# A change to a kernel

A Trainium2 kernel in raw Bass. Each change is traced through the code before it is run; then its result is given, and at the end why.

## The inputs

From the reference program:

~~~python
D_MODEL = 1024
BATCH = 1
SEQ = 256
DEPTH = 4
CHUNK = 64
N_MIXERS = 3
HEAD_DIM = 64
N_HEADS = D_MODEL // HEAD_DIM
D_FF = -(-8 * D_MODEL // (3 * 256)) * 256
RMS_EPS = 1e-6
ROPE_THETA = 10000.0
RW_DECAY_LORA = max(32, int(round(1.8 * D_MODEL ** 0.5 / 32)) * 32)
RW_AAA_LORA = max(32, int(round(1.8 * D_MODEL ** 0.5 / 32)) * 32)
RW_MV_LORA = max(32, int(round(1.3 * D_MODEL ** 0.5 / 32)) * 32)
RW_GATE_LORA = max(32, int(round(0.6 * D_MODEL ** 0.8 / 32)) * 32)
RW_GN_EPS = HEAD_DIM * 1e-5
SB_QBLOCK = 128
DS_TOPK_MAX = 256
DS_IDX_HEADS = 8
DS_IDX_DIM = 64
DS_QBLOCK = CHUNK
DS_IN_WIDTH = 3 * D_MODEL + DS_IDX_HEADS * DS_IDX_DIM + DS_IDX_DIM + DS_IDX_HEADS
N_RWKV = (DEPTH + 2) // 3
N_SB = (DEPTH + 1) // 3
N_DSA = DEPTH // 3
DEPTH_2 = 2
H_NA = 4
H_DIL = 6
H_GQ = 6
H_GKV = 2
NA_W = H_NA * HEAD_DIM
DIL_W = H_DIL * HEAD_DIM
GQ_W = H_GQ * HEAD_DIM
GKV_W = H_GKV * HEAD_DIM
D_MIX = NA_W + DIL_W + GQ_W
GRID_W = 64
NA_KH_MAX = 8
NA_KW = 16
def setup_inputs(seed=0):
    out = dict(first_inputs(seed))
    for name, value in second_inputs(seed + 1).items():
        if name != "x":
            out[name + "_2"] = value
    return out
def setup_inputs(seed=0):
    import zlib
    import numpy as np
    out = dict(_drawn_inputs(seed))
    spreads = {}
    factors = {'norm_ffn': 2.986,
     'rw_w1': 8.0,
     'rw_w2': 8.0,
     'rw_v0': 45.346,
     'rw_v1': 17.867,
     'rw_k_k': 4.075,
     'rw_ln_w': 5.504,
     'ds_q_norm': 8.0,
     'ds_k_norm': 8.0,
     'q_norm_g_2': 4.538,
     'k_norm_g_2': 4.429,
     'out_norm_g_2': 2.856,
     'norm2_g_2': 3.694,
     'conv_b_2': 5.477,
     'rw_v2': 6.867,
     'rpb_2': 3.196}
    for name, (base, spread) in spreads.items():
        noise = np.random.default_rng([zlib.crc32(name.encode()), seed]).standard_normal(out[name].shape)
        drawn = base * np.exp(spread * noise) if base else spread * noise
        out[name] = jnp.asarray(drawn.astype(out[name].dtype))
    for name, factor in factors.items():
        out[name] = (out[name] * factor).astype(out[name].dtype)
    return out
~~~

## The kernel

This version passes the check below. Parts that the changes do not touch are left out, as marked.

~~~python
import numpy as np
import concourse.bass as bass
from concourse import mybir
from contextlib import ExitStack, contextmanager
D, S, P = 1024, 256, 128
KT = D // P
NT = S // P
NH, HD = 16, 64
F_FF = 2816
FT = F_FF // P
CH = 64
N_SEL, IDX_HEADS = 64, 8
# ... lines 13 to 36 left out
for _n, _w in ([(f"mix_g{i}", KT) for i in range(6)] + [(f"ffn_g{i}", KT) for i in range(6)]
# ... lines 38 to 41 left out
               + [(f"conv{i}", 4 * FT) for i in range(2)]):
# ... lines 43 to 48 left out
class Steps:
    def __init__(self, eng, sem):
        self.eng, self.sem, self.n, self.off = eng, sem, 0, 0
    def did(self, ins):
        ins.then_inc(self.sem, 1)
        self.n += 1
    def settle(self):
        self.eng.wait_ge(self.sem, self.off + self.n)
    @contextmanager
    def repeat(self, count, per, first=0):
        with self.eng.Fori(first, first + count) as i:
            before, self.off = self.n, i * per - first * per
# ... lines 61 to 80 left out
def plan_layers(layers):
    out, u, dn, proj, part, vt, heads, pairs = [], 0, 0, 4, 0, 0, 0, 0
    tiles = us = ropes = 0
    for kind, idx in layers:
        out.append(dict(kind=kind, idx=idx, u=u, us=us, d=dn, proj=proj, part=part, vt=vt, heads=heads, pairs=pairs,
# ... lines 86 to 88 left out
                        convs=sum(o["kind"] == "ffn" and o["idx"] >= 4 for o in out),
# ... lines 90 to 94 left out
        if kind == "ffn":
            dn += FT
# ... lines 97 to 106 left out
def build_program(nc, layers, x_in, wa, wd, tab_in, vec_in, na_in, out):
    f32 = mybir.dt.float32
    ALU, ACT, AX = mybir.AluOpType, mybir.ActivationFunctionType, mybir.AxisListType
    ds = bass.ds
    plan, n_units, n_downs = plan_layers(layers)
    PARTS = len(plan)
    ctx = ExitStack()
    with ctx:
        def sb(name, shape):
            return ctx.enter_context(nc.sbuf_tensor(name, shape, f32))
        xT = sb("xT", [P, KT, S])
        hT = sb("hT", [P, KT, S])
        sq = sb("sq", [P, KT, S])
        qkv = sb("qkv", [P, 32, S])
        vtok = sb("vtok", [P, NT, D])
        oT = sb("oT", [P, KT, S])
        end_oT = nc.sbuf_base
        ring_a = sb("ring_a", [P, 4, D])
        ring_d = sb("ring_d", [P, 2, D])
        tab = sb("tab_sb", [P, TAB_W])
        vec = sb("vec_sb", [P, VEC_W])
        planes = sb("planes", [P, 8, KT * S])
        end_planes = nc.sbuf_base
        v_first = sb("v_first", [P, KT, S])
        dec = sb("dec", [P, KT * S // CH, CH + 1])
        work = sb("work", [P, 8, S])
        end_work = nc.sbuf_base
        small = sb("small", [P, 64])
        f32r = mybir.dt.float32r
        PLANE = KT * S * 4
        def split(name, shape, offset):
            return nc.alloc_sbuf_tensor_at(name, shape, f32r, offset=offset)
        at_planes, at_vtok = end_planes - 8 * PLANE, end_oT - 2 * PLANE
        w_split = split("w_split", [P, 4, 2, D], at_planes)
        d_split = split("d_split", [P, 2, 2, D], at_planes + 4 * PLANE)
        act_split = split("act_split", [P, 2, 2, S], at_planes + 6 * PLANE)
        x_split = [split("h_split", [P, 2, KT, S], at_vtok),
                   split("x_split1", [P, 2, KT, S], at_planes + 4 * PLANE),
                   split("o_split", [P, 2, KT, S], at_planes + 6 * PLANE)]
        h_split = x_split[0]
        work_r = split("work_r", [P, 8, S], end_work - 8 * S * 4)
        rw_o_split = split("rw_o_split", [P, 2, KT, S], end_oT - 2 * PLANE - 32 * S * 4)
        def T(name):
            a, w = TAB[name]
            return tab[:, a:a + w]
        def V(name, k=None):
            a, w = VEC[name]
            return vec[:, a:a + w] if k is None else vec[:, ds(k + a, 1)] if not isinstance(k, int) \
                else vec[:, a + k:a + k + 1]
# ... lines 156 to 162 stand in the diff
        sems = {}
        for n in ("const_loaded tab_loaded x_loaded x_added sq_ready ssum_ready std_ready h_ready a_used d_used "
                  "silu_ready "
                  "act_ready conv_ready dve_step act_step proj_evac vtok_done vtok_ready stored "
                  "z_done zm_ready ln_ready sp_ready suffix_done lg_ready p_ready pv_done ot_evac "
                  "e_done cos_ready k_padded s_done sm_ready nmx_ready e_ready pn_ready t_done pt_ready "
                  "nr_in nr_mm nr_std qk_ready idx_mm idx_relu idx_added na_loaded "
                  "on_sq on_sum on_std on_ready "
                  "xx_ready xm_ready lora1_mm lora1_hi lora1_ready lora2_mm lora2_ready kk_sq kk_sum kk_std kk_inv kk_spread kk_done "
                  "cum_done dec_ready dec_edge k_done bb_done kb_done rq_done a_read ka_rest kf_ready v1_mm gate_hi gate_in gate_mm gate_ready v_scaled "
                  "v_final rk_ready rk_sum bonus_ready gain_ready tok_mm tok_ready score_mm score_ready gained_side lt_ready parts_done "
                  "lz_mm lx_mm q_ready xn_mm xn_ready xt_mm0 xt_mm1 xtn_ready0 xtn_ready1 "
                  "rhs_mm rhs_ready u_mm u_ready u_side st_mm st_ready y_mm y_read gn_sq gn_var gn_std "
                  "o_raw rw_hi "
                  "w_hi w_lo dn_hi dn_lo h_raw h_hi act_raw act_hi xm_raw xm_hi  o_hi o_ready "
                  "gu_low gu_ready down_done squared squares_summed first_summed out_done wi_mm wi_ready").split():
            sems[n] = ctx.enter_context(nc.semaphore(n))
        a_loaded = [ctx.enter_context(nc.semaphore(f"a_loaded{i}")) for i in range(4)]
        d_loaded = [ctx.enter_context(nc.semaphore(f"d_loaded{i}")) for i in range(2)]
        s = sems
        block = ctx.enter_context(nc.Block())
        def norm_bank(m):
            return B[6] if plan[m]["kind"] == "rwkv" else B[2]
        def inv_rms():
            return work[:, 7, :]
        d_last = split("d_last", [P, 2, D], at_planes + 7 * PLANE)
        act_last = split("act_last", [P, 2, S], at_planes + 6 * PLANE + 4 * S * 4)
        CHN = S // CH
        RW_ORDER = (1, 3, 4, 2, 5, 0)
        flat = planes[:, :, :].rearrange("p a b -> p (a b)")
        def part(q, at, width):
            a = 7168 * q + at
            return flat[:, a:a + width]
        PAIRS = CHN // 2
        LEVEL_AT = ((0, 2048, 4096, 5120, 6144), (1024, 3072, 0, 5120, 6144))
        def level_part(what, width):
            return [part(q, LEVEL_AT[q][what], width) for q in range(PAIRS)]
        def by_parity(t):
            return t.rearrange("p (e n d) -> p e n d", e=2, n=KT)
        scb, sck = [[by_parity(t) for t in level_part(what, 4096 // 2)] for what in range(2)]
        X_, XT_, Q_ = [level_part(what, KT * P) for what in (2, 3, 4)]
        u_ = [by_parity(t) for t in Q_]
        def stream(t, g):
            return t[:, 512 * g:512 * g + 512]
        def X_of(q, h, n, e):
            a = P * n + CH * e
# ... lines 209 to 228 left out
        kk_sums = work[:, 5:7, :].rearrange("p a b -> p (a b)")
        def rows64(a):
            return work[:, a:a + 2, :].rearrange("p a b -> p (a b)").rearrange("p (n d) -> p n d", n=KT)
# ... lines 232 to 246 left out
        def score_banks(a, i):
            b = (4, 6, 4, 6)[i] if a == 0 else (4, 4, 4, 6)[i]
            return banks[:, b:b + 2, :].rearrange("p e (n d) -> p e n d", n=4)
        def u_banks():
            return banks[:, 4:6, :].rearrange("p e (n d) -> p e n d", n=KT)
# ... lines 252 to 264 left out
        def rwkv_pe(pe, L, product):
            mm, u, r = nc.tensor.matmul, L["u"], L["rw"]
            def split_of(n):
                pe.wait_ge(s["w_lo"], L["us"] + n + 1)
                return w_split[:, (u + n) % 4, :, :]
# ... lines 270 to 281 left out
            def spread(n):
                q, a = 32 * (n % 4), TAB["head_back"][0]
                cols = slice(n // 4 * S, (n // 4 + 1) * S)
                return mm(B[n % 4][:, cols], tab[q:q + 32, a:a + P], kk_sums[q:q + 32, cols], start=True, stop=True)
            def key_highs(n, p):
                w, x, o = w_split[:, (u + n) % 4, :, :], x_split[0], B[4 + n][:, 0:S]
# ... lines 288 to 291 left out
            def key_lows(n, p):
                w, x, o = w_split[:, (u + n) % 4, :, :], x_split[0], B[4 + n][:, 0:S]
# ... lines 294 to 329 left out
            def decay_rate(n):
# ... lines 331 to 333 left out
                w2a2 = w_split[:, (u + 10) % 4, :, :]
# ... lines 335 to 357 left out
            for m in range(2, 8):
                one(10 + m, 8 + m, 3)
                if m == 4:
                    pe.wait_ge(s["kk_inv"], r + 1)
# ... lines 362 to 365 left out
            if L["idx"]:
# ... lines 367 to 381 left out
            def last_rows(n, start):
# ... lines 383 to 385 left out
                if L["idx"]:
                    last = three(B[2 + n % 2][:, 0:S], g2v2, slice(32, 64), c, work_r[:, 7, :], work_r[:, 6, :])
                return last
            def receptance_piece(n):
                r3, o, ks = w_split[:, (u + 25) % 4, :, :], B[7][:, 0:S], slice(n * P, (n + 1) * P)
# ... lines 391 to 437 left out
            if L["idx"]:
# ... lines 439 to 460 left out
            def blocks(first=0, count=KT):
                for n in range(first, first + count):
# ... lines 463 to 517 left out
            def right(c, first=True, second=True):
                b, half = eight(chain_bank(c, "r")[:, :]), half_of(c)
                if first:
# ... lines 521 to 633 left out
            def out_unit(k):
                pe.wait_ge(s["w_lo"], L["us"] + 30 + k + 1)
                pe.wait_ge(s["o_ready"], 8 * L["mixers"] + k + 1)
                w, x = w_split[:, (u + 30 + k) % 4, :, :], rw_o_split
# ... lines 638 to 706 left out
            right(1, first=False)
# ... lines 708 to 734 left out
            right(3, first=False)
# ... lines 736 to 744 left out
        def rwkv_act(act, L, A, hi, root_table, inverse_root, step):
            u, r, j = L["u"], L["rw"], L["idx"]
            def split(n):
                hi(L, n)
            def xm_hi(group, p):
# ... lines 750 to 755 left out
                    act.wait_ge(s["a_used"], u + 9)
                A(x_split[group % 3][:, 0, 2 * p:2 * p + 2, :], work[:, 2 * (p % 2):2 * (p % 2) + 2, :], ACT.Copy)\
                    .then_inc(s["xm_hi"], 1)
            def evac(n, k, row):
                act.wait_ge(s["a_used"], u + n + 1)
                return A(qkv[:, row, :], B[4 + k % 4][:, 0:S], ACT.Copy).then_inc(s["proj_evac"], 1)
            for p in range(4):
                xm_hi(0, p)
            split(3)
            for n in range(8):
                xm_hi(1 + n // 4, n % 4)
                if n < 7:
                    split(4 + n)
                act.wait_ge(s["a_used"], u + n + 1)
                A(extra[:, n, :], B[4 + n % 4][:, 0:S], ACT.Square, scale=V(f"k_k_{j}", n)).then_inc(s["kk_sq"], 1)
                evac(n, n, 8 + n)
            for p in range(3):
                xm_hi(3, p)
            act.wait_ge(s["lora1_mm"], r + 1)
            step.did(A(work[0:64, 4, :], B[0][0:64, 0:S], ACT.Tanh))
            act.wait_ge(s["a_used"], u + 9)
            step.did(A(work[64:128, 4, :], B[1][64:128, 0:S], ACT.Copy))
            step.settle()
            A(work_r[:, 7, :], work[:, 4, :], ACT.Copy).then_inc(s["lora1_hi"], 1)
            xm_hi(3, 3)
            split(11)
            split(12)
            def rates(n):
                b, cols = 2 * (n // 2 % 2), slice(n % 2 * S, (n % 2 + 1) * S)
                if n < 6:
                    act.wait_ge(s["lora2_mm"], 6 * r + 2 * (n // 2) + 2)
                else:
                    act.wait_ge(s["a_used"], u + 12)
                A(cum[:, n, :], B[b][:, cols], ACT.Sigmoid, bias=V(f"w0_{j}", n))
                A(qkv[:, n, :], B[b + 1][:, cols], ACT.Sigmoid, bias=V(f"a0_{j}", n)).then_inc(s["lora2_ready"], 1)
            def falling(h):
                act.wait_ge(s["cum_done"], 8 * r + 4 * h + 4)
                A(dec[:, 16 * h:16 * h + 16, 1:CH + 1], half_rows(cum, h), ACT.Exp, scale=-KAPPA)
            def rising(h):
                A(half_rows(cum, h), half_rows(cum, h), ACT.Exp, scale=KAPPA).then_inc(s["dec_ready"], 1)
            evac(9, 8, 16)
            split(13)
            for n in range(4):
                rates(n)
            xm_hi(4, 0)
            evac(11, 9, 17)
            for n in range(4, 8):
                rates(n)
            split(14)
            xm_hi(4, 1)
            for m in range(2, 8):
# ... lines 807 to 813 stand in the diff
                    step.settle()
                    A(kk_sums, kk_sums, ACT.Exp, scale=-0.5).then_inc(s["kk_inv"], 1)
                if m == 4 or (m == 6 and j):
                    falling(m // 2 - 2)
                if m == 5 or (m == 7 and j):
                    rising(m // 2 - 2)
            split(21)
            split(22)
            act.wait_ge(s["a_used"], u + 20)
            step.did(A(work[:, 5, :], B[1][:, 0:S], ACT.Sigmoid))
            step.did(A(work[0:32, 6, :], B[3][0:32, 0:S], ACT.Sigmoid))
            if j:
                step.did(A(work[32:64, 6, :], B[2][32:64, 0:S], ACT.Copy))
            step.settle()
            rows = 64 if j else 32
            A(work_r[:, 4, :], work[:, 5, :], ACT.Copy)
            A(work_r[0:rows, 7, :], work[0:rows, 6, :], ACT.Copy).then_inc(s["gate_hi"], 1)
            def evac_r(n):
                k = 16 + n
                act.wait_ge(s["a_used"], u + (20 if n < 3 else 22) + n + 1)
                A(hT[:, n, :], B[4 + k % 4][:, 0:S], ACT.Copy).then_inc(s["proj_evac"], 1)
            split(23)
            if j == 0:
                root_table()
            split(24)
            evac_r(0)
            split(25)
            evac_r(1)
            split(26)
            evac_r(2)
            def gates(n):
                p = n % 2
                if n < 7:
                    act.wait_ge(s["gate_mm"], 7 * r + n + 1)
                else:
                    act.wait_ge(s["a_used"], u + 25)
                if j:
                    if n == 0:
                        act.wait_ge(s["xm_ready"], 24 * r + 24)
                    if n >= 4:
                        act.wait_ge(s["v_scaled"], n - 3)
                    A(work[:, n % 4, :], B[2 + p][:, 0:S], ACT.Sigmoid, bias=V("v0_", n))
                A(gate[:, n, :], B[p][:, 0:S], ACT.Copy).then_inc(s["gate_ready"], 1)
            def second_decay(i):
                n = 4 + i % 4
                t = cum[:, n, :].rearrange("p (m t) -> p m t", t=CH)
                if i < 4:
                    act.wait_ge(s["cum_done"], 8 * r + n + 1)
                    A(dec[:, 4 * n:4 * n + 4, 1:CH + 1], t, ACT.Exp, scale=-KAPPA)
                else:
                    last = A(t, t, ACT.Exp, scale=KAPPA)
                    if i == 7:
                        last.then_inc(s["dec_ready"], 1)
            def key_factor(n):
                A(qkv[:, n, :], qkv[:, n, :], ACT.Identity, bias=small[:, 56 + n:57 + n], scale=V(f"k_a_{j}", n))\
# ... lines 869 to 873 left out
            for n in range(8):
# ... lines 875 to 877 left out
                first = 2 if j else 4
                if n == first:
                    act.wait_ge(s["a_read"], r + 1)
                    act.wait_ge(s["ka_rest"], r + 1)
                if n >= first:
                    key_factor(n - first)
            split(27)
            for n in range(8 - first, 8):
# ... lines 886 to 910 left out
            def copy_u(c):
                act.wait_ge(s["u_mm"], 4 * r + c + 1)
                A(u_[c // 2][half_of(c), 0, :, :], u_banks()[half_of(c), 0, :, :], ACT.Copy, scale=-1.0)\
# ... lines 914 to 927 left out
            def gain(n):
                A(extra[:, n, :], gate[:, n, :], ACT.Copy, scale=V(f"ln_w_{j}", n)).then_inc(s["gain_ready"], 1)
# ... lines 930 to 932 left out
            root_table()
# ... lines 934 to 986 left out
        def rwkv_dve(dve, L, v, step, lo, add_banks):
            r, j, u = L["rw"], L["idx"], L["u"]
            def scaled(h):
                step.settle()
# ... lines 991 to 1000 left out
            def mixed(group, p):
# ... lines 1002 to 1005 left out
                for k in (2 * p, 2 * p + 1):
                    if group == 0:
                        dve.wait_ge(s["xx_ready"], 2 * r + k // 4 + 1)
                    last = v.scalar_tensor_tensor(out=work[:, k % 4, :], in0=sq[:, k, :], scalar=vec[:, a + k:a + k + 1],
                                                  in1=hT[:, k, :], op0=ALU.mult, op1=ALU.add)
                last.then_inc(s["xm_raw"], 1)
            def mixed_low(group, p):
                dve.wait_ge(s["xm_hi"], 24 * r + 4 * group + p + 1)
                hi_, lo_ = [x_split[group % 3][:, q, 2 * p:2 * p + 2, :] for q in range(2)]
                v.tensor_tensor(lo_, work[:, 2 * (p % 2):2 * (p % 2) + 2, :], hi_.bitcast(f32), ALU.subtract)\
# ... lines 1016 to 1049 left out
            for p in range(1, 5):
                if p < 4:
                    mixed(3, p)
                if p == 2:
                    dve.wait_ge(s["kk_sum"], r + 1)
                    v.tensor_scalar(kk_sums, B[2][:, :], 1e-24, None, ALU.max).then_inc(s["kk_std"], 1)
                if p == 4:
                    dve.wait_ge(s["lora1_hi"], r + 1)
                    v.tensor_tensor(work_r[:, 4, :], work[:, 4, :], work_r[:, 7, :].bitcast(f32), ALU.subtract)\
# ... lines 1059 to 1082 left out
            if j:
                dve.wait_ge(s["proj_evac"], L["proj"] + 16)
                for h in range(2):
                    step.did(v.tensor_tensor(both_halves(v_first, h), both_halves(v_first, h), values(h), ALU.subtract))
            dve.wait_ge(s["gate_hi"], r + 1)
            v.tensor_tensor(work_r[:, 5, :], work[:, 5, :], work_r[:, 4, :].bitcast(f32), ALU.subtract)
            g = slice(0, 64 if j else 32)
            v.tensor_tensor(work_r[g, 6, :], work[g, 6, :], work_r[g, 7, :].bitcast(f32), ALU.subtract)\
# ... lines 1091 to 1097 left out
            def value_gate(n):
                dve.wait_ge(s["gate_ready"], 8 * r + n + 1)
                v.tensor_tensor(v_first[:, n, :], v_first[:, n, :], work[:, n % 4, :], ALU.mult)\
# ... lines 1101 to 1106 left out
            def decayed(h):
                step.did(v.tensor_tensor(rows(24, h), rows(24, h), dec[:, 16 * h:16 * h + 16, 0:CH], ALU.mult))
# ... lines 1109 to 1123 left out
            def edges():
                step.did(v.tensor_scalar(small[:, 0:32].unsqueeze(2), dec[:, :, CH:CH + 1], 1.0, None, ALU.mult))
# ... lines 1126 to 1130 left out
            for h in range(2):
                ins = v.tensor_tensor(half_rows(oT, h), rows(0, h), rows(24, h), ALU.mult)
                if h == 0:
                    step.did(ins)
            ins.then_inc(s["a_read"], 1)
            if j:
                step.settle()
                value_gate(0)
            low(26)
            step.settle()
# ... lines 1141 to 1216 left out
            def gated(n):
                dve.wait_ge(s["bonus_ready"], 4 * r + n // 2 + 1)
                step.did(v.scalar_tensor_tensor(out=hT[:, n, :], in0=hT[:, n, :], scalar=V(f"ln_b_{j}", n),
# ... lines 1220 to 1225 left out
            def normed(i):
# ... lines 1227 to 1229 left out
                step.did(v.tensor_tensor(oT[:, n, t], oT[:, n, t], squares_of(i)[:, n, :], ALU.mult))
                step.settle()
# ... lines 1232 to 1317 left out
        def root_(i):
            return work[:, i % 4, :]
# ... lines 1320 to 1357 left out
        def att_pe(pe, L, unit, norm):
# ... lines 1359 to 1362 left out
            def one(n):
# ... lines 1364 to 1372 left out
                unit(L, n, 0, unit_bank(n)[:, 0:S], h_split, ready=("h_ready", 8 * L["hs"]) if n == 0 else None)
# ... lines 1374 to 1476 left out
            def out_unit(k):
                pe.wait_ge(s["w_lo"], L["us"] + N + k + 1)
                pe.wait_ge(s["o_ready"], 8 * L["mixers"] + k + 1)
                w, x = w_split[:, (u + N + k) % 4, :, :], x_split[2]
# ... lines 1481 to 1586 left out
        def att_act(act, L, A, hi, root, step, inverse_root):
            kind, H = L["kind"], L["heads"]
            f, N, lag = FIRST[kind], PROJ[kind], LAG[kind]
            tiles, gain = L["tiles"] + (5 if kind == "dsa" else 0), f"gain{GAIN_OF[kind] + L['idx']}"
            def norm_rope_in(i):
# ... lines 1592 to 1596 left out
                A(gained_(i), qkv[:, row, :], ACT.Copy, scale=V(gain, row)).then_inc(s["nr_in"], 1)
# ... lines 1598 to 1603 left out
            def exps(t, e):
                h = 2 * t + e
                act.wait_ge(s["nmx_ready"], H + h + 1)
                for qt in range(NT):
                    k = 4 * (t % 2) + 2 * e + qt
                    p_ = probs(t, e)[:, keys_of(kind, qt)]
                    last = A(p_, p_, ACT.Exp, bias=small[:, 48 + k:49 + k],
# ... lines 1611 to 1625 left out
            def segment_root(seg):
# ... lines 1627 to 1630 left out
                inverse_root(work[:, 4 + seg % 2, :], sum_bank(seg), T("eps"), 1.0 / ((b - a) * P), s["on_std"])
# ... lines 1632 to 1640 left out
            def exp_abs(h):
# ... lines 1642 to 1644 left out
                step.did(A(soft_(h), logit_(h), ACT.Abs))
            def log(t):
                for h in (2 * t, 2 * t + 1):
                    exp_abs(h)
                step.settle()
                for h in (2 * t, 2 * t + 1):
                    step.did(A(soft_(h), soft_(h), ACT.Exp, scale=-1.0))
                step.settle()
                for h in (2 * t, 2 * t + 1):
                    A(soft_(h), soft_(h), ACT.Ln, bias=1.0).then_inc(s["ln_ready"], 1)
            def weights(h):
                act.wait_ge(s["lg_ready"], h + 1)
                A(logit_(h), logit_(h), ACT.Exp).then_inc(s["p_ready"], 1)
# ... lines 1658 to 1719 left out
        def att_dve(dve, L, v, step, lo, rms_inverse, add_banks):
# ... lines 1721 to 1733 left out
            def index_rope(n):
                dve.wait_ge(s["nr_mm"], L["tiles"] + n + 1)
                t1, x = work[:, 6, :], qkv[:, 28 - (5 - n) % 5, :]
                step.did(v.tensor_tensor(t1, norm_rope_bank(L, n)[:, S:2 * S], T("sin0"), ALU.mult))
                dve.wait_ge(s["cos_ready"], L["ropes"] + n + 1)
                step.settle()
                v.tensor_tensor(x, x, t1, ALU.add).then_inc(s["qk_ready"], 1)
                dve.wait_ge(s["qk_ready"], L["tiles"] + n + 1)
            def norm_rope(i):
                rope, row, t1 = rope_of(kind, i // 2), 8 * (i % 2) + i // 2, work[:, 6, :]
                x, dst = gained_(i), qkv[:, row, :]
                dve.wait_ge(s["nr_std"], H + i + 1)
                if rope:
                    step.did(v.tensor_tensor(t1, norm_rope_bank(L, tiles - L["tiles"] + i)[:, S:2 * S],
                                             T("sin" + rope), ALU.mult))
                    dve.wait_ge(s["cos_ready"], L["ropes"] + tiles - L["tiles"] + i + 1)
                    step.settle()
                    step.did(v.tensor_tensor(t1, x, t1, ALU.add))
                    step.settle()
# ... lines 1753 to 1768 left out
            def take_eight():
                for qt in range(NT):
                    step.did(v.max(top8[:, 8 * qt:8 * qt + 8], index_scores[:, keys_of("dsa", qt)]))
                step.settle()
                for qt in range(NT):
                    row = index_scores[:, keys_of("dsa", qt)]
                    step.did(v.match_replace(row, top8[:, 8 * qt:8 * qt + 8], row, TAKEN))
                step.settle()
# ... lines 1777 to 1807 left out
            def normed(h):
                dve.wait_ge(s["e_ready"], H + h + 1)
                r_ = small[:, 8 + 2 * (h % 2):10 + 2 * (h % 2)]
                step.did(v.reciprocal(r_, small[:, 32 + 2 * (h % 4):34 + 2 * (h % 4)]))
                step.settle()
# ... lines 1813 to 1821 left out
            def segment(seg):
                dve.wait_ge(s["on_std"], 3 * r + seg + 1)
                for n in range(*SEGMENTS[seg]):
                    dve.wait_ge(s["ot_evac"], 8 * r + n + 1)
                    v.scalar_tensor_tensor(out=qkv[:, n, :], in0=qkv[:, n, :], scalar=V(f"out_g{L['idx']}", n),
                                           in1=work[:, 4 + seg % 2, :], op0=ALU.mult, op1=ALU.mult)\
# ... lines 1828 to 1844 left out
            for n in range(pv_slot(L, 7) + 2):
# ... lines 1846 to 1904 left out
                if kind == "dsa":
# ... lines 1906 to 1911 left out
                    if n == 13:
                        step.did(v.tensor_scalar(index_scores, index_scores, TAKEN / 2, NEG, ALU.is_gt, ALU.mult))
                        step.settle()
# ... lines 1915 to 1918 left out
        def att_pool(pool, L):
# ... lines 1920 to 1926 left out
            if L["kind"] == "multi":
                pool.wait_ge(s["h_ready"], 8 * (L["hs"] + 1))
                pool.dma_start(hT[:, :, :].rearrange("p a b -> p (a b)"), na_in[L["idx"], :, :])\
# ... lines 1930 to 1933 left out
        def _(sp):
# ... lines 1935 to 1943 left out
            for L in plan:
                n_units_here = UNITS[L["kind"]]
                if L["kind"] == "ffn":
                    def two_tiles(i, first):
                        for j in range(4):
                            load(L, j, i)
                        if first and L["part"] == 0:
                            sp.dma_start(tab[:, FIRST_W:TAB_W], tab_in[:, FIRST_W:TAB_W])\
                                .then_inc(s["tab_loaded"], 16)
                        for j in range(2):
                            if first and plan[L["part"] - 1]["kind"] == "rwkv":
                                sp.wait_ge(s["o_raw"], 5 * plan[L["part"] - 1]["rw"] + 5)
                            if not (first and L["d"] + j < 2):
# ... lines 1957 to 1960 left out
                    with sp.Fori(1, FT // 2) as i:
# ... lines 1962 to 1964 left out
                    for n in range(4):
                        load(L, n)
                    if L["part"] == 0:
                        sp.dma_start(tab[:, FIRST_W:TAB_W], tab_in[:, FIRST_W:TAB_W]).then_inc(s["tab_loaded"], 16)
                    with sp.Fori(0, (looped - 4) // 4) as i:
                        for j in range(4):
                            load(L, 4 + j, i)
                    for n in range(looped, n_units_here):
                        load(L, n)
            sp.wait_ge(s["x_added"], 8 * (PARTS + 1))
            sp.dma_start(out, xT[:, :, :]).then_inc(s["stored"], 16)
            sp.wait_ge(s["stored"], 16)
        @block.tensor
        def _(pe):
            mm = nc.tensor.matmul
            pe.wait_ge(s["const_loaded"], 32)
            def norm(L):
                m = L["part"]
                if m == 0:
                    pe.wait_ge(s["first_summed"], 1)
                    for k in range(2):
                        last = mm(norm_bank(m)[:, 0:S], T("ones"), sq[:, k, :], start=(k == 0), stop=(k == 1))
                elif L["kind"] == "rwkv":
                    for k in range(KT):
                        pe.wait_ge(s["sq_ready"], 8 * L["rw"] + k + 1)
                        last = mm(norm_bank(m)[:, 0:S], T("ones"), sq[:, k, :], start=(k == 0), stop=(k == KT - 1))
                else:
                    pe.wait_ge(s["squares_summed"], L["hs"] + 1)
                    for k in range(2):
                        last = mm(norm_bank(m)[:, 0:S], T("ones"), sq[:, k, :], start=(k == 0), stop=(k == 1))
                last.then_inc(s["ssum_ready"], 1)
            def product(dst, w, x, ready=None):
                for k in range(KT):
                    if ready:
                        pe.wait_ge(s[ready[0]], ready[1] + k + 1)
                    ks = slice(k * P, (k + 1) * P)
                    mm(dst, w[:, 0, ks], x[:, 0, k, :], start=(k == 0), stop=False)
                    mm(dst, w[:, 0, ks], x[:, 1, k, :], start=False, stop=False)
                    last = mm(dst, w[:, 1, ks], x[:, 0, k, :], start=False, stop=(k == KT - 1))
                return last
            def unit(L, n, i, dst, x, skipped=0, ready=None):
                pe.wait_ge(s["w_lo"], i * 4 + (L["us"] + n - skipped + 1))
                product(dst, w_split[:, (L["u"] + n) % 4, :, :], x, ready).then_inc(s["a_used"], 1)
            def ffn(L):
                f, d = L["d"] // FT, L["d"]
                def wide_gate_up(i, q):
# ... lines 2011 to 2025 stand in the diff
                def block_of(m, w, x, first=False, final=False):
                    o, ms = B[m // 2][:, (m % 2) * S:(m % 2 + 1) * S], slice(m * P, (m + 1) * P)
                    mm(o, w[:, 0, ms], x[:, 0, :], start=(first and m % 2 == 0), stop=False, skip_group_check=True)
                    mm(o, w[:, 0, ms], x[:, 1, :], start=False, stop=False, skip_group_check=True)
                    return mm(o, w[:, 1, ms], x[:, 0, :], start=False, stop=final, skip_group_check=True)
                def down(i, q, first=False):
                    pe.wait_ge(s["act_ready"], i * 2 + (FT * f + q + 1))
                    pe.wait_ge(s["dn_lo"], i * 2 + (d + q + 1))
                    for m in range(KT):
                        last = block_of(m, d_split[:, q, :, :], act_split[:, q, :, :], first)
                    last.then_inc(s["d_used"], 1)
                def last_two():
                    pe.wait_ge(s["act_ready"], FT * f + FT)
                    pe.wait_ge(s["dn_lo"], d + FT)
                    for m in range(KT):
                        a = block_of(m, d_split[:, 0, :, :], act_split[:, 0, :, :])
                        b = block_of(m, d_last, act_last, final=True)
                        if m == KT - 1:
                            a.then_inc(s["d_used"], 1)
                            b.then_inc(s["d_used"], 1)
                        elif m % 2:
                            b.then_inc(s["down_done"], 1)
                gate_up(0, 0, first=True)
# ... lines 2049 to 2064 stand in the diff
                if L["kind"] == "rwkv":
                    norm(L)
                if L["kind"] == "ffn":
                    ffn(L)
                elif L["kind"] == "rwkv":
                    rwkv_pe(pe, L, product)
                else:
                    att_pe(pe, L, unit, norm)
        @block.scalar
        def _(act):
            A = nc.scalar.activation
            step = Steps(act, s["act_step"])
            nc.scalar.preload_act_table_set("natural_log_exp_and_others")
            act.wait_ge(s["const_loaded"], 32)
            def hi(L, n, i=0, skipped=0):
                u = L["u"] + n
                act.wait_ge(a_loaded[u % 4], i * 16 + 16 * (u // 4 + 1))
                if u >= 4 or not isinstance(i, int) or i:
                    act.wait_ge(s["a_used"], i * 4 + (u - 3))
                A(w_split[:, u % 4, 0, :], ring_a[:, u % 4, :], ACT.Copy).then_inc(s["w_hi"], 1)
            def root_table():
                nc.scalar.preload_act_table_set("natural_log_exp_and_others")
            def inverse_root(dst, src, bias, scale, sem):
                step.did(A(dst, src, ACT.Ln, bias=bias, scale=scale))
                step.settle()
                A(dst, dst, ACT.Exp, scale=-0.5).then_inc(sem, 1)
            def norm(L):
                m = L["part"]
                if m:
                    for n in range(early(L)):
                        hi(L, n)
                if L["kind"] == "rwkv" and m:
                    root_table()
                for k in range(KT):
                    act.wait_ge(s["x_added"], 8 * m + k + 1)
                    if L["kind"] == "rwkv":
                        A(sq[:, k, :], xT[:, k, :], ACT.Square).then_inc(s["sq_ready"], 1)
                    else:
                        A(h_split[:, 0, k, :], xT[:, k, :], ACT.Copy, scale=V(gain_of(L), k)).then_inc(s["h_hi"], 1)
                if L["kind"] == "rwkv":
                    if m == 0:
                        hi(L, 0)
                        hi(L, 1)
                        for k in range(KT // 2, KT):
                            last = A(hT[:, k, :], xT[:, k, :], ACT.Copy, scale=V(gain_of(L), k))
                        last.then_inc(s["gained_side"], 1)
                    root(L)
                else:
                    for b in range(4):
                        squares(b)
                    root_table()
# ... lines 2116 to 2123 left out
            def ffn(L):
                f, u = L["d"] // FT, L["u"]
                def tile_pair(i, final, wide=False):
                    for q in range(2):
                        if not (final and q):
# ... lines 2129 to 2134 left out
                        if final and q:
# ... lines 2136 to 2143 left out
                        if L["idx"] < 4:
                            act.wait_ge(s["gu_ready"], i * 2 + (FT * f + q + 1))
                            A(work[:, 2 * q, :], work[:, 2 * q, :], ACT.Silu).then_inc(s["silu_ready"], 1)
                        else:
                            act.wait_ge(s["conv_ready"], i * 2 + (FT * L["convs"] + q + 1))
                            A(work[:, 2 * q, :], work[:, 4 + q, :], ACT.Gelu).then_inc(s["silu_ready"], 1)
                        act.wait_ge(s["act_raw"], i * 2 + (FT * f + q + 1))
                        a_ = act_last if final and q else act_split[:, q, :, :]
                        A(a_[:, 0, :], work[:, 2 * q + 1, :], ACT.Copy).then_inc(s["act_hi"], 1)
                tile_pair(0, False)
                with act.Fori(1, FT // 2 - 1) as i:
                    tile_pair(i, False, L["idx"] < 4)
                tile_pair(FT // 2 - 1, True)
            for L in plan:
# ... lines 2158 to 2160 left out
                elif L["kind"] == "rwkv":
                    rwkv_act(act, L, A, hi, root_table, inverse_root, step)
# ... lines 2163 to 2165 left out
        def _(dve):
# ... lines 2167 to 2172 left out
            def lo(L, n, i=0, skipped=0):
                u = L["u"] + n
                dve.wait_ge(s["w_hi"], i * 4 + (L["us"] + n - skipped + 1))
                v.tensor_tensor(w_split[:, u % 4, 1, :], ring_a[:, u % 4, :], w_split[:, u % 4, 0, :].bitcast(f32),
# ... lines 2177 to 2179 left out
            def norm(L):
                if L["part"] == 0:
                    for b in range(1, 4):
                        dve.wait_ge(s["sq_ready"], 2 * b + 2)
                        if b > 1:
                            step.settle()
                        ins = v.tensor_tensor(sq[:, 0:2, :], sq[:, 0:2, :], sq[:, 2 * b:2 * b + 2, :], ALU.add)
                        if b < 3:
                            step.did(ins)
                        else:
                            ins.then_inc(s["first_summed"], 1)
                dve.wait_ge(s["x_added"], 8 * (L["part"] + 1))
                if L["part"] == 0:
                    lo(L, 0)
                    lo(L, 1)
                for k in range(KT if L["part"] else KT // 2):
                    last = v.tensor_scalar(hT[:, k, :], xT[:, k, :], V(gain_of(L), k), None, ALU.mult)
                step.did(last)
                if L["part"] == 0:
                    dve.wait_ge(s["gained_side"], 1)
                rms_inverse(L)
            def h_low(L, k):
                dve.wait_ge(s["h_hi"], 8 * L["hs"] + k + 1)
                v.scalar_tensor_tensor(out=h_split[:, 1, k, :], in0=xT[:, k, :], scalar=V(gain_of(L), k),
                                       in1=h_split[:, 0, k, :].bitcast(f32), op0=ALU.mult, op1=ALU.subtract)\
                    .then_inc(s["h_ready"], 1)
            def add_squares(L):
                for b in range(1, 4):
                    dve.wait_ge(s["squared"], 4 * L["hs"] + b + 1)
                    if b > 1:
                        step.settle()
                    ins = v.tensor_tensor(sq[:, 0:2, :], sq[:, 0:2, :], sq[:, 2 * b:2 * b + 2, :], ALU.add)
                    if b < 3:
                        step.did(ins)
                    else:
                        ins.then_inc(s["squares_summed"], 1)
            def next_h_low(L, *ks):
                if L["part"] + 1 < PARTS and plan[L["part"] + 1]["kind"] != "rwkv":
                    for k in ks:
                        h_low(plan[L["part"] + 1], k)
            def ffn(L):
                f, u, conv = L["d"] // FT, L["u"], L["idx"] >= 4
                if conv:
                    a = VEC[f"conv{L['idx'] - 4}"][0]
                def tile_pair(i, final, wide=False):
                    for q in range(2):
                        if not (final and q):
                            lo(L, 2 * q + 2, i)
                            lo(L, 2 * q + 3, i)
                        if isinstance(i, int) and i == 0 and q == 0:
                            rms_inverse(L)
                        dve.wait_ge(s["dn_hi"], i * 2 + (L["d"] + q + 1))
# ... lines 2232 to 2238 stand in the diff
                            step.settle()
                            summed = gu
                        else:
                            dve.wait_ge(s["a_used"], i * 4 + (u + 2 * q + 2))
                        v.tensor_tensor(gu, summed,
                                        inv_rms().unsqueeze(1).broadcast_to([P, 2, S]), ALU.mult)\
                            .then_inc(s["gu_ready"], 1)
                        if conv:
                            g, c = work[:, 2 * q, :], work[:, 4 + q, :]
                            w = [vec[:, ds(i * 8 + (a + 4 * q + j), 1)] if not isinstance(i, int) else
                                 vec[:, a + 8 * i + 4 * q + j:a + 8 * i + 4 * q + j + 1] for j in range(4)]
                            dve.wait_ge(s["gu_ready"], i * 2 + (FT * f + q + 1))
                            step.did(v.tensor_scalar(c, g[:, 0:S], w[1], w[3], ALU.mult, ALU.add))
                            step.settle()
                            step.did(v.scalar_tensor_tensor(out=c[:, 1:S], in0=g[:, 0:S - 1], scalar=w[0],
                                                            in1=c[:, 1:S], op0=ALU.mult, op1=ALU.add))
                            step.settle()
                            v.scalar_tensor_tensor(out=c[:, 0:S - 1], in0=g[:, 1:S], scalar=w[2],
                                                   in1=c[:, 0:S - 1], op0=ALU.mult, op1=ALU.add)\
                                .then_inc(s["conv_ready"], 1)
                        dve.wait_ge(s["silu_ready"], i * 2 + (FT * f + q + 1))
                        v.tensor_tensor(work[:, 2 * q + 1, :], work[:, 2 * q, :], work[:, 2 * q + 1, :], ALU.mult)\
                            .then_inc(s["act_raw"], 1)
                        dve.wait_ge(s["act_hi"], i * 2 + (FT * f + q + 1))
                        a_ = act_last if final and q else act_split[:, q, :, :]
                        v.tensor_tensor(a_[:, 1, :], work[:, 2 * q + 1, :], a_[:, 0, :].bitcast(f32), ALU.subtract)\
                            .then_inc(s["act_ready"], 1)
                tile_pair(0, False)
                with step.repeat(FT // 2 - 2, 4 if conv else 2, 1) as i:
                    tile_pair(i, False, not conv)
                tile_pair(FT // 2 - 1, True)
                for n in range(between_banks(L)):
                    next_lo(L, n)
                for b in range(4):
                    if b < 2:
                        next_lo(L, between_banks(L) + b)
                    if b < 3:
                        dve.wait_ge(s["down_done"], 3 * f + b + 1)
                    else:
                        dve.wait_ge(s["d_used"], L["d"] + FT)
                    x2 = xT[:, 2 * b:2 * b + 2, :].rearrange("p a b -> p (a b)")
                    v.tensor_tensor(x2, x2, B[b][:, :], ALU.add).then_inc(s["x_added"], 2)
                    if b in (1, 2):
                        next_h_low(L, 2 * b - 2, 2 * b - 1)
                next_h_low(L, 4, 5, 6, 7)
            def between_banks(L):
# ... lines 2285 to 2288 left out
            def add_banks(L, banks):
                for n in range(KT):
                    next_lo(L, n)
                for b in range(4):
# ... lines 2293 to 2297 left out
                    v.tensor_tensor(x2, x2, B[banks[b]][:, :], ALU.add).then_inc(s["x_added"], 2)
# ... lines 2299 to 2320 left out
def gain_of(L):
    return f"ffn_g{L['idx']}" if L["kind"] == "ffn" else f"mix_g{MIXER_GAIN[L['kind'], L['idx']]}"
# ... lines 2323 to 2401 left out
def layout(layers, I):
    A, Dn = [], []
    for kind, idx in layers:
        if kind == "ffn":
            gu = I["ffn_w_gu"][idx] if idx < 4 else I["w_gate_up_2"][idx - 4]
            dn = I["ffn_w_down"][idx] if idx < 4 else I["w_down_2"][idx - 4]
            b = blocks(gu)
            A.append(np.stack([b[:FT], b[FT:]], 1).reshape(2 * FT, P, D))
            Dn.append(dn.reshape(FT, P, D))
# ... lines 2411 to 2417 left out
        elif kind == "multi":
            w = I["w_in_2"][idx]
# ... lines 2420 to 2423 left out
            A += [in_pairs(blocks(np.concatenate([qa, qd, qc, ka, kd, spread(kc), va, vd, spread(vc)], 1)), "multi", PAIR_ORDER),
                  np.asarray(I["w_out_2"][idx]).reshape(KT, P, D)[list(PAIR_ORDER)]]
        elif kind == "rwkv":
            w = I["rw_w_rkv"][idx]
            v1 = I["rw_v1"][0] if idx else np.zeros((D, LORA_V), np.float32)
            v2 = I["rw_v2"][0] if idx else np.zeros((LORA_V, D), np.float32)
            g1, g2 = I["rw_g1"][idx], I["rw_g2"][idx]
            last = np.concatenate([g2[P:], v2, np.zeros((64, D), np.float32)], 0)
            A += [blocks(w[1]),
                  blocks(np.concatenate([I["rw_w1"][idx], I["rw_a1"][idx]], 1)),
                  blocks(w[2])[:1], np.concatenate([I["rw_w2"][idx], I["rw_a2"][idx]], 0)[None],
                  blocks(w[2])[1:],
                  blocks(padded(np.concatenate([g1[:, P:], v1], 1), P)), blocks(g1[:, :P]), blocks(w[0])[:3],
                  g2[None, :P], last[None], blocks(w[0])[3:], np.asarray(I["rw_w_out"][idx]).reshape(KT, P, D)]
# ... lines 2438 to 2446 left out
    for l in range(2):
# ... lines 2448 to 2451 left out
        put(f"conv{l}", cw.reshape(4, FT, P).transpose(2, 1, 0).reshape(P, 4 * FT))
# ... lines 2453 to 2488 left out
~~~

## The check

Each version is built for the chip and then run in the instruction-level simulator with its race detector on. The run must end, and the outputs must be finite and agree with the reference within bounds. A version can fail by a data race, a semaphore race, a deadlock, NaN or inf, wrong values, a read of memory that it has not written, or a refusal by the build. The simulator fills memory that was never written with NaN and refuses most reads of bytes that still belong to an earlier tile.

## Change 1, to the kernel above

~~~diff
--- before.py
+++ after.py
@@ -156,7 +156,7 @@
         banks = ctx.enter_context(nc.psum_tensor("banks", [P, 8, 512], f32))
         B = [banks[:, i, :] for i in range(8)]
         def wide_half(q, a):
-            return banks[:, 4 + 2 * q:6 + 2 * q, a * S:(a + 1) * S]
+            return banks[:, 6 - 2 * q:8 - 2 * q, a * S:(a + 1) * S]
         def wide_tail(q):
             return hT[:, 2 * q:2 * q + 2, :]
         WIDE = FT - 4
@@ -807,7 +807,7 @@
                 split(13 + m)
                 xm_hi(4 + m // 4, m % 4)
                 evac(10 + m, 8 + m, 16 + m)
-                if m == 3:
+                if m == 1:
                     root_table()
                     act.wait_ge(s["kk_std"], r + 1)
                     step.did(A(kk_sums, kk_sums, ACT.Ln))
@@ -2011,15 +2011,15 @@
                     for g in range(2):
                         n = 2 * q + g
                         pe.wait_ge(s["w_lo"], i * 4 + (L["us"] + n + 1))
-                        w, o = w_split[:, (L["u"] + n) % 4, :, :], B[4 + n]
+                        w, o = w_split[:, (L["u"] + n) % 4, :, :], B[6 - 2 * q + g]
                         for k in range(KT):
                             ks = slice(k * P, (k + 1) * P)
                             mm(o, w[:, 0, ks], h_split[:, :, k, :], start=(k == 0), stop=False)
                             last = mm(o[:, 0:S], w[:, 1, ks], h_split[:, 0, k, :], start=False, stop=(k == KT - 1))
                         last.then_inc(s["a_used"], 1)
-                def gate_up(i, q, first=False):
+                def gate_up(i, q, first=False, bank=4):
                     for g in range(2):
-                        unit(L, 2 * q + g, i, B[4 + q][:, g * S:(g + 1) * S], h_split,
+                        unit(L, 2 * q + g, i, B[bank + q][:, g * S:(g + 1) * S], h_split,
                              ready=("h_ready", 8 * L["hs"]) if first and g == 0 else None)
                         if first and g == 1:
                             norm(L)
@@ -2049,16 +2049,18 @@
                 gate_up(0, 1)
                 down(0, 0, first=True)
                 repeated = wide_gate_up if L["idx"] < 4 else gate_up
-                if L["idx"] < 4:
-                    pe.wait_ge(s["gu_ready"], FT * f + 2)
                 with pe.Fori(1, FT // 2 - 1) as i:
                     repeated(i, 0)
                     down(i - 1, 1)
                     repeated(i, 1)
                     down(i, 0)
-                gate_up(FT // 2 - 1, 0)
-                pe.wait_ge(s["gu_ready"], FT * f + FT - 2)
-                gate_up(FT // 2 - 1, 1)
+                if L["idx"] < 4:
+                    gate_up(FT // 2 - 1, 0, bank=6)
+                    gate_up(FT // 2 - 1, 1, bank=6)
+                else:
+                    gate_up(FT // 2 - 1, 0)
+                    pe.wait_ge(s["gu_ready"], FT * f + FT - 2)
+                    gate_up(FT // 2 - 1, 1)
                 down(FT // 2 - 2, 1)
                 last_two()
             for L in plan:
@@ -2232,7 +2234,7 @@
                         dd = d_last if final and q else d_split[:, q, :, :]
                         v.tensor_tensor(dd[:, 1, :], ring_d[:, q, :], dd[:, 0, :].bitcast(f32),
                                         ALU.subtract).then_inc(s["dn_lo"], 1)
-                        gu, summed = work[:, 2 * q:2 * q + 2, :], B[4 + q][:, :].rearrange("p (a b) -> p a b", a=2)
+                        gu, summed = work[:, 2 * q:2 * q + 2, :], B[(6 if final and not conv else 4) + q][:, :].rearrange("p (a b) -> p a b", a=2)
                         if wide:
                             dve.wait_ge(s["gu_low"], i * 2 + (WIDE * f + q - 1))
                             step.did(v.tensor_tensor(gu, wide_half(q, 0), wide_tail(q), ALU.add))
~~~

### Trace

1. The diff, hunk by hunk.
 - `wide_half(q, a)`: `banks[:, 6-2q:8-2q, ...]`, so q=0 is banks 6,7 and q=1 is banks 4,5 (before: 4,5 and 6,7).
 - `rwkv_act`: the block holding `root_table()`, the `kk_std` wait, the `Ln`, the settle, and the `Exp` that raises `kk_inv` moves from `m == 3` to `m == 1`.
 - `wide_gate_up`: output `B[6 - 2*q + g]`. `gate_up` gains `bank=4` and writes `B[bank + q]`.
 - PE `ffn`: the `gu_ready >= FT*f + 2` wait before the loop is removed. For idx < 4 the last two `gate_up` calls use `bank=6` with no `gu_ready` wait; for idx >= 4 they are unchanged.
 - DVE `tile_pair`: `summed` reads `B[6+q]` when final and not conv, else `B[4+q]`.

2. Bank names, writer against reader. Wide trip, q=0: PE writes B[6], B[7]; `wide_half(0, 0)` is `banks[:, 6:8, 0:S]`. For q=1: PE writes B[4], B[5]; `wide_half(1, 0)` is `banks[:, 4:6, 0:S]`. These agree. The half with a=1 is consumed in ACT lines left out (2136 to 2143), and those are not guessed at. Final pair, idx < 4: PE writes B[6] for q=0 and B[7] for q=1, and DVE reads `B[6 + q]`. First pair (i=0): PE uses B[4], B[5] and DVE reads `B[4 + q]`, since final is False. All printed pairs match.

3. Does the removed `gu_ready >= FT*f + 2` wait open a PSUM overlap on trip i=1? `repeated(1, 0)` now writes banks 6,7, while DVE may still read B[5] of pair 0: different banks. `repeated(1, 1)` writes 4,5. Before it stands `down(0, 1)`, which waits `act_ready >= FT*f + 2`. DVE's increment for (0,1) follows `act_hi`, which follows `act_raw`, `silu_ready` and `gu_ready` of that pair, so the read of B[5] has completed, and B[4] sooner. That line orders it.

4. Middle trip i=5. `repeated(5, 0)` overwrites banks 6,7, last read for (4,0). The preceding `down(4, 0)` waits `act_ready >= 8 + FT*f + 1`, the increment after those reads; DVE had also waited `gu_low`, so the staged half came first. `repeated(5, 1)` overwrites 4,5 of (4,1), and `down(4, 1)` waits `8 + FT*f + 2`. While ACT or DVE reads one bank pair, PE writes the other or banks 0 to 3 in `down`. No shared bank x quadrant remains.

5. Last trip and tail. FT = 22, so the loop runs i = 1..9. `gate_up(10, 0, bank=6)` writes B[6]; its last reader was (9,0), closed by `down(9, 0)` waiting `act_ready >= 18 + 22f + 1`. `gate_up(10, 1, bank=6)` writes B[7], also last used by (9,0), with the same closure. DVE may meanwhile read 4,5 for (9,1), or B[6] for (10,0) against PE on B[7]: disjoint banks. The dropped `FT*f + FT - 2` wait guards no reuse here. In B[6] the g=0 group is complete before g=1's start clears the bank's written bits, so no accumulation is cut. The next layer's PE work comes after `last_two`, which waits `act_ready >= 22f + 22`, past DVE's reads of B[6], B[7].

6. Conv layers keep `bank=4`, `B[4 + q]` and the `gu_ready` wait; `"6 if final and not conv else 4"` gives 4. Nothing changes for them.

7. The rwkv hunk. Which loop encloses `if m == 1`? The printed head is `for m in range(2, 8):`, and its body begins `split(13 + m)`, `xm_hi(4 + m // 4, m % 4)`, `evac(10 + m, 8 + m, 16 + m)`. Trips are m = 2, 3, 4, 5, 6, 7. Trips 0 and 1 are written out by hand before it: `xm_hi(4, 0)`, `evac(11, 9, 17)`, `split(14)`, `xm_hi(4, 1)`. Unit numbers confirm this: m=2 gives `split(15)` and `evac(12, 10, 18)`, the next in line. Thus m never equals 1 inside the loop.

8. Consequence: `act.wait_ge(s["kk_std"], r + 1)`, the `Ln`, the settle, and `A(kk_sums, kk_sums, ACT.Exp, scale=-0.5).then_inc(s["kk_inv"], 1)` are never emitted, in either rwkv layer. Is there another increment of `kk_inv`? Among the printed lines this is the only one. The earlier stages lead to it: PE raises `kk_sum`, DVE clamps and raises `kk_std`, ACT then makes the inverse root. A second producer in omitted lines would have made the passing version's count 2 per layer against a wait of `r + 1`, so none is expected.

9. Who waits? PE, in its own `for m in range(2, 8)`: `one(10 + m, 8 + m, 3)` and then `if m == 4: pe.wait_ge(s["kk_inv"], r + 1)`. For the first rwkv layer r = 0, so the wait needs 1 while the semaphore stays 0. PE has issued units 12, 13 and 14 and stops. ACT passes `evac(14, ...)` at `a_used >= u + 15`, then at m=5 `evac(15, ...)` needs `a_used >= u + 16`. Unit 15 is behind PE's stopped wait, so ACT stops too. DVE later needs `gate_hi`, which ACT never reaches. No engine can raise `kk_inv`.

10. Does the `Steps` counter break as well? `step.did` and `step.settle` are skipped together at build time, so later thresholds still agree with the increments; that is no separate fault. The missing `root_table()` could affect the table in use for `falling(0)`, but no output is reached from it.

11. Is rwkv really in the plan? N_RWKV = (4 + 2) // 3 = 2, and `layout` emits rwkv weights, so the path runs at least once.

12. Weighing: the FFN bank swap is sound on its printed lines, each reuse being closed by an `act_ready` wait in `down`. The moved condition is dead code inside `range(2, 8)`, so `kk_inv` has no increment and PE's wait at m == 4 holds on every schedule. The forecast is a deadlock in the first rwkv layer, before any output is stored.

Verdict before the run: it deadlocks (chance of passing: 2 in 100).

### Result

The version deadlocked.

~~~text
DeadlockException: Deadlock detected!
simulate(): machine quiescent with 29 timeline(s) still parked — deadlock:
  core 0 I-114: parked on SemWait { wait: SyncWait { sync_type: semaphore, id: 215, ant_name: Some("w_lo"), wait_mode: sem_ge_imm, wait_value: Some(19), wait_reg: None }, receive_overhead_ns: 0 }
  core 0 I-14192: parked on SemWait { wait: SyncWait { sync_type: semaphore, id: 222, ant_name: Some("xm_raw"), wait_mode: sem_ge_imm, wait_value: Some(22), wait_reg: None }, receive_overhead_ns: 4 }
  core 0 I-1473: parked on SemWait { wait: SyncWait { sync_type: semaphore, id: 160, ant_name: Some("kk_inv"), wait_mode: sem_ge_imm, wait_value: Some(1), wait_reg: None }, receive_overhead_ns: 12 }
  core 0 I-17536: parked on SemWait { wait: SyncWait { sync_type: semaphore, id: 161, ant_name: Some("kk_spread"), wait_mode: sem_ge_imm, wait_value: Some(8), wait_reg: None }, receive_overhead_ns: 7 }
[cut]
~~~

## Trying a fix

Steps 7 to 9 found this: the message's `kk_inv` wait for 1 (I-1473) is PE's `r + 1` at `m == 4` with r = 0, unmet because `if m == 1:` never holds in `range(2, 8)`. A repair must emit that block; `m == 2` is the earliest trip. The message is cut.

~~~diff
--- before.py
+++ after.py
@@ -808,5 +808,5 @@
                 xm_hi(4 + m // 4, m % 4)
                 evac(10 + m, 8 + m, 16 + m)
-                if m == 1:
+                if m == 2:
                     root_table()
                     act.wait_ge(s["kk_std"], r + 1)
~~~

The block is emitted once per rwkv layer, before ACT needs unit 15, so PE gets `kk_inv`. Its `kk_std` wait is safe: DVE raises it at `p == 2`, before the low lora half at `p == 4`, on which the finished `rates` likely depend. All sigmoids of `rates` precede the table load, and no count changes. The risk is a hidden fault in the bank swap, whose printed reuses are ordered, or a left-out use of work rows 5 and 6. Chance of passing: 88 in 100.

The patched version passed the check.

The run confirms that emitting the block at `m == 2` cures the fault: `kk_inv` gets its increment in each rwkv layer, still one trip before the old `m == 3`. The bank swap is kept whole, and the block moves by one trip instead of the two that the diff wrote. No run tested the bank swap alone, and the patched version was not run on a chip. The forecast leaned on left-out lines, marked as likely, for the link from the low lora half to `rates`.

## Why change 1 failed

The deciding rule comes from the code: a wait whose increment is never emitted cannot end. The old test `m == 3` lay inside `range(2, 8)`, which protected the earlier kernel. The Trainium skill's page on debugging hangs lists unsatisfiable semaphore waits as a cause of hangs, so a chip would hang as well (not run).

The trace in hindsight. The forecast of a deadlock was right, and by the right cause; steps 7 to 9 decided it.

Step 9 differs from the run in at least one detail: "then at m=5 `evac(15, ...)` needs `a_used >= u + 16`" is given as ACT's stop. The message shows a wait for `xm_raw` 22, which is 4*5 + 1 + 1, the count for `xm_hi(5, 1)`. That call precedes the `evac`, so ACT likely stopped there; its wait line is left out.

Step 8 expected no second producer of `kk_inv` in left-out lines; the parked wait for 1 shows that none ran before the stop. The bank swap of steps 2 to 5 is unchanged in the patched version, which passes with it in the simulator. The left-out ACT lines of step 2 stay unread.

To carry over. When a guarded block in an unrolled Python loop is moved to another index, check that the index lies in the loop's range; if it does not, list every semaphore increment that vanishes and the waits that need it.
